# A change to a kernel

A Trainium2 kernel in Tile. Each change is traced through the code before it is run; then its result is given, and at the end why.

## The reference

~~~python
import jax, jax.numpy as jnp
from jax import lax
import numpy as np
D_MODEL = 1024
BATCH = 1
SEQ = 1024
DEPTH = 2
CHUNK = 64
HEAD_DIM = 64
ATT_HEADS = 6
ATT_WIDTH = ATT_HEADS * HEAD_DIM
ATT_LEFT_CHUNKS = 8
ATT_BAND = (ATT_LEFT_CHUNKS + 1) * CHUNK
REL_CLIP = 128
CONV_WIDTH = D_MODEL // 4
CONV_KERNEL = 31
RET_HEADS = 6
RET_WIDTH = RET_HEADS * HEAD_DIM
D_MIX = ATT_WIDTH + CONV_WIDTH + RET_WIDTH
D_IN = 3 * ATT_WIDTH + 2 * CONV_WIDTH + 4 * RET_WIDTH
SPLITS = (ATT_WIDTH, 2 * ATT_WIDTH, 3 * ATT_WIDTH,
          3 * ATT_WIDTH + 2 * CONV_WIDTH,
          3 * ATT_WIDTH + 2 * CONV_WIDTH + RET_WIDTH,
          3 * ATT_WIDTH + 2 * CONV_WIDTH + 2 * RET_WIDTH,
          3 * ATT_WIDTH + 2 * CONV_WIDTH + 3 * RET_WIDTH)
D_FF = 4 * D_MODEL
ROPE_BASE = 10000.0
EPS = 1e-6
NEG_INF = -1e30
kernel_name = "hybrid_chunk_attn_conv_retention_encoder"
def rms_norm(x, g):
    xf = x.astype(jnp.float32)
    y = xf * lax.rsqrt(jnp.mean(xf * xf, axis=-1, keepdims=True) + EPS)
    return (y * g.astype(jnp.float32)).astype(x.dtype)
def layer_norm(x):
    xf = x.astype(jnp.float32)
    mu = jnp.mean(xf, axis=-1, keepdims=True)
    var = jnp.mean(jnp.square(xf - mu), axis=-1, keepdims=True)
    return (xf - mu) * lax.rsqrt(var + EPS)
def chunk_attention(q, k, v, rel_bias):
    b, s, _ = q.shape
    nc = s // CHUNK
    shp = (b, nc, CHUNK, ATT_HEADS, HEAD_DIM)
    q = q.reshape(shp) * (HEAD_DIM ** -0.5)
    k = k.reshape(shp)
    v = v.reshape(shp)
    pad = ((0, 0), (ATT_LEFT_CHUNKS, 0), (0, 0), (0, 0), (0, 0))
    kp, vp = jnp.pad(k, pad), jnp.pad(v, pad)
    band_idx = jnp.arange(nc)[:, None] + jnp.arange(ATT_LEFT_CHUNKS + 1)[None, :]
    kb = kp[:, band_idx].reshape(b, nc, ATT_BAND, ATT_HEADS, HEAD_DIM)
    vb = vp[:, band_idx].reshape(b, nc, ATT_BAND, ATT_HEADS, HEAD_DIM)
    scores = jnp.einsum('bnqhd,bnkhd->bnhqk', q, kb).astype(jnp.float32)
    qpos = jnp.arange(CHUNK)
    kpos = jnp.arange(ATT_BAND)
    rel = qpos[:, None] + ATT_LEFT_CHUNKS * CHUNK - kpos[None, :]
    rel_idx = jnp.clip(rel, -REL_CLIP, REL_CLIP) + REL_CLIP
    bias = rel_bias[:, rel_idx].astype(jnp.float32)
    key_chunk = jnp.arange(nc)[:, None] + (kpos // CHUNK)[None, :] - ATT_LEFT_CHUNKS
    valid = key_chunk >= 0
    scores = jnp.where(valid[None, :, None, None, :], scores + bias[None, None], NEG_INF)
    p = jax.nn.softmax(scores, axis=-1).astype(v.dtype)
    o = jnp.einsum('bnhqk,bnkhd->bnqhd', p, vb)
    return o.reshape(b, s, ATT_WIDTH)
def conv_module(u, conv_w, conv_b, ln_g, ln_b):
    a, gate = jnp.split(u, 2, axis=-1)
    y = a * jax.nn.sigmoid(gate)
    y = jnp.pad(y, ((0, 0), (CONV_KERNEL - 1, 0), (0, 0)))
    y = lax.conv_general_dilated(y, conv_w[:, None, :], (1,), 'VALID',
                                 dimension_numbers=('NWC', 'WIO', 'NWC'),
                                 feature_group_count=CONV_WIDTH) + conv_b
    y = layer_norm(y) * ln_g.astype(jnp.float32) + ln_b.astype(jnp.float32)
    return jax.nn.silu(y).astype(u.dtype)
def rotary(x, pos):
    half = HEAD_DIM // 2
    inv = 1.0 / (ROPE_BASE ** jnp.linspace(0.0, 1.0, half, dtype=jnp.float32))
    ang = pos[:, None] * inv[None, :]
    cos = jnp.cos(ang)[None, :, None, :]
    sin = jnp.sin(ang)[None, :, None, :]
    x1 = x[..., :half].astype(jnp.float32)
    x2 = x[..., half:].astype(jnp.float32)
    out = jnp.concatenate([x1 * cos - x2 * sin, x2 * cos + x1 * sin], axis=-1)
    return out.astype(x.dtype)
def retention(q, k, v, g):
    b, s, _ = q.shape
    nc = s // CHUNK
    dt = q.dtype
    pos = jnp.arange(s, dtype=jnp.float32)
    q = rotary(q.reshape(b, s, RET_HEADS, HEAD_DIM), pos)
    k = rotary(k.reshape(b, s, RET_HEADS, HEAD_DIM), pos) * (HEAD_DIM ** -0.5)
    shp = (b, nc, CHUNK, RET_HEADS, HEAD_DIM)
    qc, kc, vc = q.reshape(shp), k.reshape(shp), v.reshape(shp)
    log_g = jnp.log1p(-(2.0 ** (-5.0 - jnp.arange(RET_HEADS, dtype=jnp.float32))))
    idx = jnp.arange(CHUNK, dtype=jnp.float32)
    diff = idx[:, None] - idx[None, :]
    intra = jnp.where(diff >= 0, jnp.exp(jnp.maximum(diff, 0.0) * log_g[:, None, None]), 0.0)
    xi = jnp.exp((idx + 1.0)[None, :] * log_g[:, None]).astype(dt)
    zeta = jnp.exp((CHUNK - 1.0 - idx)[None, :] * log_g[:, None]).astype(dt)
    gamma_c = jnp.exp(CHUNK * log_g).astype(dt)
    sc = jnp.einsum('bnihd,bnjhd->bnhij', qc, kc) * intra.astype(dt)
    y_intra = jnp.einsum('bnhij,bnjhe->bnihe', sc, vc)
    kv = jnp.einsum('bnjhd,hj,bnjhe->nbhde', kc, zeta, vc)
    def step(state, kv_n):
        return state * gamma_c[None, :, None, None] + kv_n, state
    _, state_prev = lax.scan(step, jnp.zeros_like(kv[0]), kv)
    y_cross = jnp.einsum('bnihd,hi,nbhde->bnihe', qc, xi, state_prev)
    y = (y_intra + y_cross).reshape(b, s, RET_HEADS, HEAD_DIM)
    y = layer_norm(y).reshape(b, s, RET_WIDTH)
    return (jax.nn.silu(g.astype(jnp.float32)) * y).astype(dt)
def hybrid_layer(x, g_mix_pre, g_mix_post, g_mlp_pre, g_mlp_post, w_in, rel_bias,
                 conv_w, conv_b, conv_ln_g, conv_ln_b, w_out, w_up, w_down):
    h = rms_norm(x, g_mix_pre)
    u = h @ w_in
    aq, ak, av, cu, rq, rk, rv, rg = jnp.split(u, SPLITS, axis=-1)
    y_att = chunk_attention(aq, ak, av, rel_bias)
    y_conv = conv_module(cu, conv_w, conv_b, conv_ln_g, conv_ln_b)
    y_ret = retention(rq, rk, rv, rg)
    mix = jnp.concatenate([y_att, y_conv, y_ret], axis=-1) @ w_out
    x = x + rms_norm(mix, g_mix_post)
    h = rms_norm(x, g_mlp_pre)
    f = jnp.square(jax.nn.relu(h @ w_up)) @ w_down
    return x + rms_norm(f, g_mlp_post)
def setup_inputs(seed: int = 0) -> dict:
    key = jax.random.key(seed)
    ks = jax.random.split(key, 16)
    f32 = jnp.float32
    def nrm(k, shape, scale):
        return jax.random.normal(k, shape, f32) * scale
    def gain(k, shape):
        return 1.0 + nrm(k, shape, 0.02)
    return {
        "x": nrm(ks[0], (BATCH, SEQ, D_MODEL), 1.0),
        "norm_mix_pre": gain(ks[1], (DEPTH, D_MODEL)),
        "norm_mix_post": gain(ks[2], (DEPTH, D_MODEL)),
        "norm_mlp_pre": gain(ks[3], (DEPTH, D_MODEL)),
        "norm_mlp_post": gain(ks[4], (DEPTH, D_MODEL)),
        "w_in": nrm(ks[5], (DEPTH, D_MODEL, D_IN), D_MODEL ** -0.5),
        "attn_rel_bias": nrm(ks[6], (DEPTH, ATT_HEADS, 2 * REL_CLIP + 1), 0.5),
        "conv_w": nrm(ks[7], (DEPTH, CONV_KERNEL, CONV_WIDTH), CONV_KERNEL ** -0.5),
        "conv_b": nrm(ks[8], (DEPTH, CONV_WIDTH), 0.02),
        "conv_ln_g": gain(ks[9], (DEPTH, CONV_WIDTH)),
        "conv_ln_b": nrm(ks[10], (DEPTH, CONV_WIDTH), 0.02),
        "w_out": nrm(ks[11], (DEPTH, D_MIX, D_MODEL), D_MIX ** -0.5),
        "w_up": nrm(ks[12], (DEPTH, D_MODEL, D_FF), D_MODEL ** -0.5),
        "w_down": nrm(ks[13], (DEPTH, D_FF, D_MODEL), D_FF ** -0.5),
    }
def reference(x, norm_mix_pre, norm_mix_post, norm_mlp_pre, norm_mlp_post, w_in,
              attn_rel_bias, conv_w, conv_b, conv_ln_g, conv_ln_b, w_out, w_up, w_down):
    for l in range(DEPTH):
        x = hybrid_layer(x, norm_mix_pre[l], norm_mix_post[l], norm_mlp_pre[l], norm_mlp_post[l],
                         w_in[l], attn_rel_bias[l], conv_w[l], conv_b[l], conv_ln_g[l],
                         conv_ln_b[l], w_out[l], w_up[l], w_down[l])
    return x
_drawn_inputs = setup_inputs
def setup_inputs(seed=0):
    import zlib
    import numpy as np
    out = dict(_drawn_inputs(seed))
    spreads = {}
    factors = {'norm_mlp_pre': 8.658,
     'norm_mlp_post': 10.132,
     'conv_ln_g': 10.615,
     'conv_ln_b': 10.976,
     'norm_mix_post': 2.976,
     'attn_rel_bias': 2.929}
    for name, (base, spread) in spreads.items():
        noise = np.random.default_rng([zlib.crc32(name.encode()), seed]).standard_normal(out[name].shape)
        drawn = base * np.exp(spread * noise) if base else spread * noise
        out[name] = __import__('jax').numpy.asarray(drawn.astype(out[name].dtype))
    for name, factor in factors.items():
        out[name] = (out[name] * factor).astype(out[name].dtype)
    return out
~~~

## The kernel

This version passes the check below. Parts that the changes do not touch are left out, as marked.

~~~python
from contextlib import ExitStack
import numpy as np
import concourse.bass as bass
import concourse.tile as tile
from concourse import mybir
from concourse._compat import with_exitstack
F32 = mybir.dt.float32
F32R = mybir.dt.float32r
AF = mybir.ActivationFunctionType
ALU = mybir.AluOpType
PSUM = bass.MemoryType.PSUM
DRAM = bass.MemoryType.DRAM
P = 128
S = 1024
D = 1024
NT = S // P
KT = D // P
# ... lines 18 to 23 left out
LAG = 100
LEFTS = [0, 4, 1, 5, 2, 6, 3, 7]
# ... lines 26 to 49 left out
):
    nc = tc.nc
    const = ctx.enter_context(tc.tile_pool(name="const", bufs=1))
    dram = ctx.enter_context(tc.tile_pool(name="dram", bufs=1, space=DRAM))
# ... lines 54 to 69 stand in the diff
        return banks[i]
    ring = ["d", "s", "r"]
    def dense_bank():
        ring.append(ring.pop(0))
        return bank(ring[-1])
    class Block:
        def __init__(self, pool, name, stays):
            self.pool, self.name, self.stays = pool, name, stays
# ... lines 78 to 83 stand in the diff
        return [b[:, 1024 * i:1024 * i + 1024] for i in range(2)]
    def load_const(src, shape, name):
        t = const.tile(shape, F32, name=name)
        nc.sync.dma_start(out=t, in_=src)
# ... lines 88 to 90 left out
    class Weights:
        def __init__(self, blocks):
            self.raw, self.n = quad(blocks[0].tile()), 0
            self.hi, self.lo = [[quad(b.tile(F32R)) for b in blocks[i:i + 2]] for i in (1, 3)]
        def load(self, src, ncols):
            i = self.n % 8
            self.n += 1
            raw, hi, lo = self.raw[:, i % 4, :], self.hi[i // 4][:, i % 4, :], self.lo[i // 4][:, i % 4, :]
            nc.sync.dma_start(out=raw[:, :ncols], in_=src)
            nc.scalar.copy(hi[:, :ncols], raw[:, :ncols])
            nc.vector.tensor_tensor(
                out=lo[:, :ncols], in0=raw[:, :ncols], in1=hi[:, :ncols].bitcast(F32), op=ALU.subtract
            )
            return hi, lo
# ... lines 105 to 113 left out
    def mm3(ps, a_hi, a_lo, b_hi, b_lo, first, last, more=False):
        nc.tensor.matmul(ps, lhsT=a_hi, rhs=b_hi, start=first, stop=False, skip_group_check=more)
        nc.tensor.matmul(ps, lhsT=a_hi, rhs=b_lo, start=False, stop=False, skip_group_check=more)
        nc.tensor.matmul(ps, lhsT=a_lo, rhs=b_hi, start=False, stop=last, skip_group_check=more)
    class HT:
        def __init__(self, blocks):
            self.h = [[quad(blocks[2 * i + j].tile(F32R)) for j in range(2)] for i in range(2)]
            self.l = [[quad(blocks[4 + 2 * i + j].tile(F32R)) for j in range(2)] for i in range(2)]
        def hi(self, half, k):
            return self.h[half][k // 4][:, k % 4, :]
        def lo(self, half, k):
            return self.l[half][k // 4][:, k % 4, :]
        def put(self, half, j, cs, ps):
            hi, lo = self.h[half][j][:, :, cs], self.l[half][j][:, :, cs]
            nc.scalar.copy(hi, ps)
            nc.vector.tensor_tensor(out=lo, in0=ps, in1=hi.bitcast(F32), op=ALU.subtract)
    class Quarters:
# ... lines 131 to 142 stand in the diff
        if xt is None:
            xt = epool.tile([P, D], F32, name="xt")
        n = D // parts
        for c in range(parts):
            nc.sync.dma_start(out=xt[:, c * n:(c + 1) * n], in_=x_src[t * P:(t + 1) * P, c * n:(c + 1) * n])
        return xt
    def prenorm(t, xt, h, gpre, ht, lag, parts=1):
        n = D // parts
        ss = small.tile([P, parts], F32, name=f"ss{parts}")
        for c in range(parts):
            square_sum(ss[:, c:c + 1], xt[:, c * n:(c + 1) * n], h[:, c * n:(c + 1) * n])
        if parts > 1:
            r = rstd_sum(ss)
        else:
            r = rstd_of(ss, 1, float(D), 1.0, EPS)
        for c in range(parts):
# ... lines 159 to 164 stand in the diff
                ps = bank("ot"[j]).rearrange("p (a b) -> p a b", b=P)
                for i in range(4):
                    k = 4 * j + i
                    nc.tensor.transpose(out=ps[:, i, :], in_=h[:, k * P:(k + 1) * P], identity=ident)
            ht.put(half, j, slice(tl * P, (tl + 1) * P), ps)
    def rstd_sum(ss):
        ms = small.tile([P, 1], F32, name="ms2h")
        nc.vector.tensor_scalar(out=ms, in0=ss[:, 0:1], scalar1=ss[:, 1:2], scalar2=1.0 / D,
# ... lines 173 to 177 left out
    def residual(t, xt, zs, ss, gpost, x_dst, pool=None):
        for c in range(2):
            cs = slice(c * 512, (c + 1) * 512)
# ... lines 181 to 185 left out
        for c in range(2):
            cs = slice(c * 512, (c + 1) * 512)
# ... lines 188 to 190 left out
    def load_gain(pool, src, l, name, g=None):
# ... lines 192 to 195 left out
    class Groups(dict):
        def pop(self, key):
            got = dict.pop(self, key)
            return got if isinstance(got[0], tuple) and len(got[0]) == 2 and not isinstance(got[0][1], int) else load_group(got)
# ... lines 200 to 215 left out
    def sub(eng, out, a, b):
        eng.tensor_tensor(out=out, in0=a, in1=b, op=ALU.subtract)
    def add(eng, out, a, b):
        eng.tensor_tensor(out=out, in0=a, in1=b, op=ALU.add)
    def parts_of(raw, hi, lo):
# ... lines 221 to 343 stand in the diff
        KIND = {1: 0, 2: 1, 3: 2, 4: 3, 5: 4, 6: 5, 7: 6}
        SEQ = [1, 6, 2, 5, 7, 3, 4]
        def load_f(i, g):
            b, raw = take()
            nc.sync.dma_start(out=raw.rearrange("p (g n) -> p g n", g=2),
                              in_=fd[KIND[i], 2 * g:2 * g + 2].rearrange("g p n -> p g n"))
            return b, raw
        def load_w(g, j, n):
            b, raw = take()
# ... lines 353 to 358 left out
        def product(ps, f, w, more):
            for t in range(4):
                o = ps[t // 2][:, 512 * (t % 2):512 * (t % 2) + 512]
                ts = slice(t * P, (t + 1) * P)
                for k in range(4):
                    mm3(o, f[0][:, k, ts], f[1][:, k, ts], w[0][:, k, :], w[1][:, k, :], k == 0 and not more, k == 3, more)
# ... lines 365 to 369 left out
        G, fst, wst = {}, {}, {}
        def prepare(n):
# ... lines 372 to 374 left out
            if i == 1:
                G.update({name: load_w(g, j, k) for name, j, k in (("11", 0, 0), ("12", 0, 1), ("22", 1, 1), ("21", 1, 0))})
                raw = G["11"]
# ... lines 378 to 382 left out
            elif i == 4:
                raw = G["21"]
                sub(V, raw[1], raw[1], G["t2"][1])
                give(G["t2"][0])
            else:
                raw = {2: G["21"], 5: G["11"], 7: G["12"], 3: G["22"]}[i]
            wst[n] = stage(raw[1])
            if i not in (1, 2, 6):
                give(raw[0])
            f = load_f(i, g)
            fst[n] = stage(f[1])
# ... lines 394 to 400 stand in the diff
                sets.reverse()
                first, second = sets
            ps = first if i in (1, 2, 7, 4) else second
            product(ps, fst[n][0], wst[n][0], i in (2, 3, 4))
# ... lines 405 to 413 stand in the diff
                for h in range(2):
                    add(V, halves(acc[name])[h], ps[h], halves(acc[name])[h])
            if g == NG - 1 and i == 6:
# ... lines 417 to 430 stand in the diff
            weights.__init__(wb)
            prep_in(l + 1, 0)
            prep_now(("in", l + 1, 0))
        for t in range(NT):
            cs = slice(512 * (t % 4), 512 * (t % 4) + 512)
            z = [acc[name][:, cs] for name in (("c11", "c12") if t < 4 else ("c21", "c22"))]
            xt, h = bufs[2 * (t % 4)], bufs[2 * (t % 4) + 1]
            ss = small.tile([P, 2], F32, name="sss", bufs=NT)
# ... lines 439 to 445 left out
    ht = HT(kept[0:8])
    with tc.tile_pool(name="epi0", bufs=3, reuse_waits="tile") as epool:
        for t in range(NT):
            parts = 2 if t < 2 else 1
            xt = load_x(t, x_in, epool, parts)
            if t == 0:
                gpre = load_gain(epool, g_mix_pre, 0, "gpre")
                ident = load_const(c_ident, [P, P], "ident")
# ... lines 454 to 459 left out
    sin = load_const(c_sin, [P, NT, 32], "sin")
    dec = load_const(c_dec, [P, 3, NT, 4], "dec")
# ... lines 462 to 464 left out
    nc.gpsimd.memset(far[64:P, 0:64], BIG)
    x_cur = x_in
    hblocks, wblocks = kept[0:8], kept[8:13]
# ... lines 468 to 477 stand in the diff
            z0 = {t: kT[1 + i // 2][:, 512 * (i % 2):512 * (i % 2) + 512] for i, t in enumerate(LEFTS[:4])}
            z0.update({t: vf[:, 512 * i:512 * i + 512] for i, t in enumerate(LEFTS[4:])})
            z1 = U.rearrange("p h c -> p (h c)").rearrange("p (z c) -> p z c", z=3)
            sss = [small.tile([P, 2], F32, name="sss", bufs=NT) for _ in range(NT)]
# ... lines 482 to 488 stand in the diff
                    split[t, kh] = mh, ml
                return split[t, kh]
            def out_steps(wt, c, t, z, mq, alloc, tag=None):
                ps = bank(tag) if tag else dense_bank()
                for kh in range(KT // mq):
                    mh, ml = out_split(t, kh, mq, alloc)
                    if kh + 1 < KT // mq:
                        out_split(t, kh + 1, mq, alloc)
                    split.pop((t, kh))
                    for i in range(mq):
                        k = mq * kh + i
                        yield lambda: mm3(ps, mh[:, i, :], ml[:, i, :], wt[k][0], wt[k][1], k == 0, k == KT - 1)
                nc.scalar.copy(z, ps)
                square_sum(sss[t][:, c:c + 1], ps, ps)
            mixer(tc, l, locals_=dict(
                dram=dram, small=small, ident=ident, cos=cos, sin=sin, dec=dec, tri=tri,
                far=far, rel_bias=rel_bias, conv_w=conv_w, conv_p=conv_p, mm3=mm3, rstd_of=rstd_of,
                bank=bank, dense_bank=dense_bank, groups=groups, prep_in=prep_in, prep_out=prep_out, ht=ht, mix=mix,
                mp=mp, kT=kT, V=V, U=U, out_split=out_split, out_steps=out_steps, z0=z0,
            ))
            with tc.tile_pool(name=f"oe{l}", bufs=2, reuse_waits="tile") as epool:
                gpost = load_gain(mp, g_mix_post, l, "ks0", vf[:, 2048:3072])
                gpre = load_gain(mp, g_mlp_pre, l, "ks0")
                quarters = Quarters(hblocks)
                wt = groups.pop(("out", l, 1))
                turns = ["ks1", "ks2"]
                def right_part():
# ... lines 516 to 534 stand in the diff
def mixer(tc, l, locals_):
    nc = tc.nc
    L = locals_
    dram, small, ident = L["dram"], L["small"], L["ident"]
    cos, sin, dec, tri, far = L["cos"], L["sin"], L["dec"], L["tri"], L["far"]
    mm3, rstd_of, groups, prep_in, prep_out = L["mm3"], L["rstd_of"], L["groups"], L["prep_in"], L["prep_out"]
    ht, mix, bank, dense_bank = L["ht"], L["mix"], L["bank"], L["dense_bank"]
    mp, kT, V, U = L["mp"], L["kT"], L["V"], L["U"]
    with ExitStack() as late:
        cpool = tc.alloc_tile_pool(name=f"cv{l}", bufs=2, reuse_waits="tile")
# ... lines 545 to 559 left out
        cw = mp.tile([P, 2, CK], F32, name="cw")
        nc.sync.dma_start(out=cw, in_=L["conv_w"][l])
        cp = mp.tile([P, 2, 3], F32, name="cp")
        nc.sync.dma_start(out=cp, in_=L["conv_p"][l])
        nc.vector.tensor_scalar_mul(cw, cw, 0.5)
        nc.vector.tensor_scalar_mul(cp[:, :, 1:3], cp[:, :, 1:3], 0.5)
        ypad = [cpool.tile([P, CK - 1 + S], F32, name=f"ypad{b}", bufs=1) for b in range(2)]
# ... lines 567 to 573 stand in the diff
            ps = [dense_bank() for _ in cts]
            for k in range(KT):
                for j, ct in enumerate(cts):
                    mm3(ps[j], wt[k][0][:, ct * P:(ct + 1) * P], wt[k][1][:, ct * P:(ct + 1) * P],
                        ht.hi(half, k), ht.lo(half, k), k == 0, k == KT - 1)
            return ps
        def units_N(wt, n, ts):
            ps = [dense_bank() for _ in ts]
            for k in range(KT):
                for j, t in enumerate(ts):
                    half, tl = divmod(t, 4)
# ... lines 585 to 588 left out
        def split_keys(p, src, cs):
# ... lines 590 to 593 left out
            ops = []
            for hh in range(2):
                hs, os = slice(64 * hh, 64 * hh + 64), slice(64 - 64 * hh, 128 - 64 * hh)
                ops += [
# ... lines 598 to 600 left out
                    lambda hs=hs, os=os, hh=hh: nc.vector.tensor_tensor(
                        out=klo[hs, cs], in0=src[hs, :], in1=twin[hh][hs, cs].bitcast(F32), op=ALU.subtract),
                ]
            return ops
        class Att:
            def __init__(self, p, i):
                self.p, self.i = p, i
                self.j0 = max(0, i - 4)
                self.nk = (i - self.j0 + 1) * P
# ... lines 610 to 616 stand in the diff
                    nc.scalar.copy(self.qs[hs, hh, :], q[hs, :])
                    nc.vector.tensor_tensor(out=self.qs[ls, hh, :], in0=q[hs, :],
                                            in1=self.qs[hs, hh, :].bitcast(F32), op=ALU.subtract)
# ... lines 620 to 651 left out
            def turn(self, hh, c):
                nj = self.nk // P
                b0, b1 = ((0, min(nj, 3)), (3, nj))[c]
                if b0 >= b1:
                    return
                sb = self.sb[hh]
                pps = bank("t")
                for j in range(b0, b1):
                    nc.tensor.transpose(out=pps[:, (j - b0) * P:(j - b0 + 1) * P],
                                        in_=sb[:, j * P:(j + 1) * P], identity=ident)
                (nc.vector.tensor_copy if c == hh else nc.scalar.copy)(
                    sb[:, b0 * P:b1 * P], pps[:, 0:(b1 - b0) * P])
            def values(self, hh):
# ... lines 665 to 667 left out
                if hh == 0:
                    self.o = wk.tile([P, P], F32, name="att_o", bufs=3)
                ops = bank("o")[:, 0:64]
                for j in range(nj):
                    nc.tensor.matmul(ops, lhsT=sb[:, j * P:(j + 1) * P],
                                     rhs=V[:, self.j0 + j, h * 64:(h + 1) * 64], start=j == 0, stop=j == nj - 1)
                nc.vector.tensor_scalar(out=self.o[:, 64 * hh:64 * hh + 64], in0=ops, scalar1=self.rden[hh],
                                        scalar2=None, op0=ALU.mult)
# ... lines 676 to 682 stand in the diff
            def tap(k):
                src = v4(ypad[b][:, half * 512 + k:half * 512 + k + 512])
                if k == 0:
                    nc.vector.tensor_scalar(out=acc, in0=src, scalar1=cw[:, b, 0:1], scalar2=cp[:, b, 0:1],
                                            op0=ALU.mult, op1=ALU.add)
                else:
                    nc.vector.scalar_tensor_tensor(out=acc, in0=src, scalar=cw[:, b, k:k + 1], in1=acc,
                                                   op0=ALU.mult, op1=ALU.add)
            for k in range(CK):
                steps.append(lambda k=k: tap(k))
            return steps
# ... lines 694 to 700 stand in the diff
            nc.vector.bn_aggr(mv, st)
            r = rstd_of(mv[:, 1:2], 1, 1.0, 1.0, EPS)
            buf = wk.tile([P, 640], F32, name="sb", bufs=5)
            n, z = buf[:, 0:256], buf[:, 256:512]
            nc.vector.tensor_scalar(out=n, in0=ps, scalar1=mv[:, 0:1], scalar2=r, op0=ALU.subtract, op1=ALU.mult)
            return t, n, z
        def conv_post2(t, n, z):
            ps2 = bank("o")[:, 0:256]
            for b in range(2):
                nc.tensor.transpose(out=ps2[:, b * P:(b + 1) * P], in_=n[:, b * P:(b + 1) * P], identity=ident)
            th = n
            for b in range(2):
# ... lines 713 to 719 stand in the diff
            nc.gpsimd.memset(state[p], 0.0)
        def ret_a(p, t, ps):
            qk0 = wk.tile([P, 256], F32, name="qk0", bufs=1)
            v = wk.tile([P, P], F32, name="rv", bufs=1)
            th = wk.tile([P, P], F32, name="rth", bufs=2)
            sg = th
# ... lines 726 to 757 left out
        def ret_values(p, t, qk, v, sg, qkT, sc):
# ... lines 759 to 780 left out
            for hh in range(2):
                hs = slice(64 * hh, 64 * hh + 64)
                nc.vector.scalar_tensor_tensor(out=y[:, hs], in0=y[:, hs], scalar=mv[:, hh, 0:1], in1=sg[:, hs],
                                               op0=ALU.subtract, op1=ALU.mult)
            y2 = y.rearrange("p (h d) -> p h d", h=2)
            nc.vector.tensor_tensor(out=y2, in0=y2, in1=r.unsqueeze(2).broadcast_to([P, 2, 64]), op=ALU.mult)
            return p, t, y
# ... lines 788 to 794 stand in the diff
            else:
                prep_out(l, 0)
            return groups.pop(("in", l, g))
        def v_units(wt, ts):
            for t0 in ts:
                for j, ps in enumerate(units_N(wt, 384, (t0, t0 + 1))):
                    nc.scalar.copy(V[:, t0 + j, :], ps[:, :384])
        v_units(nxt(0), (0, 2))
        wt = nxt(1)
        for half in range(2):
            for b in range(2):
                pg, pa = units_T(wt, (2 * b, 2 * b + 1), half)
                th = cpool.tile([P, 512], F32, name="gth")
# ... lines 808 to 825 left out
        wt = nxt(2)
        for half in range(2):
# ... lines 828 to 830 left out
        wt = nxt(3)
        for half in range(2):
# ... lines 833 to 836 left out
        wk = late.enter_context(tc.tile_pool(name=f"wk{l}", bufs=2, reuse_waits="tile"))
        atts = [Att(p, i) for p in range(3) for a in range(4) for i in (a, a + 4)]
        rets = [(p, t) for p in range(3) for t in range(NT)]
        N = len(rets)
        wts, parts, convs = {}, {}, {}
# ... lines 842 to 854 left out
            def step(at, fn, m, lim=N):
                if 0 <= m < lim:
                    c.append((at, lambda: fn(m)))
# ... lines 858 to 909 left out
        with tc.manual_schedule(engines={mybir.EngineType.PE}):
# ... lines 911 to 923 left out
    step = i[:, None] + P * np.arange(NT) + 1.0
# ... lines 925 to 947 left out
def kernel(**inputs):
# ... lines 949 to 959 left out
    for name in _ORDER:
        v = np.ascontiguousarray(a[name])
        arrays[f"in_{name}_dram"] = v
        args.append(nc.dram_tensor(f"in_{name}_dram", v.shape, mybir.dt.from_np(v.dtype), kind="ExternalInput").ap())
    args.append(nc.dram_tensor("out_0_dram", (S, D), F32, kind="ExternalOutput").ap())
# ... lines 965 to 968 left out
~~~

## The check

Each version is built for the chip and then run in the instruction-level simulator with its race detector on. The run must end, and the outputs must be finite and agree with the reference within bounds. A version can fail by a data race, a semaphore race, a deadlock, NaN or inf, wrong values, a read of memory that it has not written, or a refusal by the build. The simulator fills memory that was never written with NaN and refuses most reads of bytes that still belong to an earlier tile. Tile gives a tile its slot at its first write; tiles of one tag take their slots in the order in which the code first writes them, while other ready work may be reordered; a deadlock over slots is found when the kernel is built. The race detector takes semaphore waits and drains, with what follows from them, as order. Queue order serves between TensorE's matmuls and transposes, except in the row-tile case below; on another engine it does not order a compute instruction's write after an earlier compute instruction's read, whatever the distance. It also counts as data races, when nothing orders them, two engines on one PSUM bank and 32-partition quadrant, reads included; two matmuls from different row tiles of one tiling mode into one bank and quadrant; and two Pool instructions in which different Q7 cores both read or both write the same 16 partitions, the cores being counted from each operand's start partition. A wait on an engine's compute instruction covers its earlier compute instructions. Most reads of SBUF or PSUM bytes last written under another tensor's name are refused, padding included.

## Change 1, to the kernel above

~~~diff
--- before.py
+++ after.py
@@ -54,16 +54,26 @@
     small = ctx.enter_context(tc.tile_pool(name="small", bufs=4))
     bpool = ctx.enter_context(tc.tile_pool(name="bpool", bufs=1))
     places = {"d": [0, 1], "s": [2, 3], "r": [4, 5], "o": [6], "t": [7]}
-    pool_now = []
-    banks = []
-    def open_psum(n):
-        if pool_now:
-            pool_now.pop().release()
-        pool = tc.alloc_tile_pool(name="psum", bufs=1, space=PSUM, reuse_waits="tile")
-        pool_now.append(pool)
-        return [pool.tile([P, 4096 // n], F32, name=f"pb{n}_{i}") for i in range(n)]
-    banks.extend(open_psum(8))
-    ctx.callback(lambda: pool_now.pop().release())
+    pools, banks = {}, {}
+    def open_psum(order, n):
+        for i in reversed(order):
+            if i in pools:
+                pools.pop(i).release()
+        got = []
+        for i in order:
+            pools[i] = tc.alloc_tile_pool(name=f"psum{i}", bufs=1, space=PSUM, reuse_waits="tile",
+                                          side="left" if i < 2 else "right")
+            got.append([pools[i].tile([P, 1024 // n], F32, name=f"pb{n}_{i}_{j}") for j in range(n)])
+        return got
+    STACKS = ([0, 1], [3, 2])
+    def as_banks():
+        for order in STACKS:
+            for i, pair in zip(order, open_psum(order, 2)):
+                banks[2 * i], banks[2 * i + 1] = pair
+    def as_pairs(which):
+        return [pair[0] for pair in open_psum(STACKS[which], 1)]
+    as_banks()
+    ctx.callback(lambda: [pools[i].release() for i in (1, 0, 2, 3)])
     def bank(tag):
         i = places[tag][0]
         places[tag].append(places[tag].pop(0))
@@ -78,6 +88,16 @@
         def tile(self, dt=F32):
             return self.pool.tile([P, 2048], dt, name=self.name)
     kept = [Block(bpool, f"kb{i}", True) for i in range(13)]
+    kblock = Block(bpool, "kk", True)
+    class Double:
+        def __init__(self, name):
+            self.name = name
+        def tile(self):
+            return bpool.tile([P, 4096], F32, name=self.name)
+        def two(self):
+            t = self.tile()
+            return t[:, 0:2048], t[:, 2048:4096]
+    doubles = Double("ma"), Double("mb")
     def quad(b):
         return b.rearrange("p (a n) -> p a n", a=4)
     def halves(b):
@@ -131,12 +151,18 @@
         def __init__(self, blocks):
             self.raw = {(j, n): blocks[2 * j + n].tile() for j in range(2) for n in range(2)}
             self.parts = {j: [quad(blocks[4 + 2 * j + i].tile(F32R)) for i in range(2)] for j in range(2)}
+            self.t2 = None
         def put(self, half, j, cs, ps):
-            nc.scalar.copy(quad(self.raw[j, half])[:, :, cs], ps)
+            raw = quad(self.raw[j, half])[:, :, cs]
+            nc.scalar.copy(raw, ps)
             if half == 0:
                 hi, lo = [b[:, :, cs] for b in self.parts[j]]
                 nc.scalar.copy(hi, ps)
                 nc.vector.tensor_tensor(out=lo, in0=ps, in1=hi.bitcast(F32), op=ALU.subtract)
+            else:
+                t1 = quad(self.raw[0, 0])[:, :, cs]
+                out, sub = (t1, t1) if j == 0 else (quad(self.t2)[:, :, cs], t1)
+                nc.vector.tensor_tensor(out=out, in0=raw, in1=sub, op=ALU.subtract)
     def square_sum(ss, t, junk):
         nc.scalar.activation(out=junk, in_=t, func=AF.Square, accum_out=ss)
     def load_x(t, x_src, epool, parts=1, xt=None):
@@ -159,6 +185,10 @@
             cs = slice(c * n, (c + 1) * n)
             nc.vector.scalar_tensor_tensor(out=h[:, cs], in0=xt[:, cs], scalar=r, in1=gpre[:, cs],
                                            op0=ALU.mult, op1=ALU.mult)
+        if lag is None:
+            return
+        turn_tile(t, h, ht, lag)
+    def turn_tile(t, h, ht, lag=0):
         half, tl = divmod(t, 4)
         for j in range(2):
             with tc.high_priority(offset=-lag):
@@ -221,123 +251,160 @@
         nc.scalar.copy(hi, raw)
         nc.vector.tensor_tensor(out=lo, in0=raw, in1=hi.bitcast(F32), op=ALU.subtract)
         return hi, lo
-    def feed_up(l, quarters, hb, wb, fb, fd, pairs):
-        R, V = quarters.raw, nc.vector
-        rows = {1: quarters.parts[0], 2: quarters.parts[1]}
-        def moving_sums():
-            t1, t3, t4, t2 = R[0, 0], R[0, 1], R[1, 0], fb[0].tile()
-            sub(V, t1, R[0, 1], R[0, 0])
-            sub(V, t2, R[1, 1], t1)
-            sub(V, t4, R[1, 0], t2)
-            for i, raw, hi, lo in ((6, t2, fb[1], fb[2]), (7, t3, fb[3], fb[4]), (5, t1, fb[5], fb[6]),
-                                   (4, t4, fb[0], hb[1]), (3, R[1, 1], hb[0], hb[2])):
-                if i == 7:
-                    sub(V, t3, R[1, 1], t3)
-                rows[i] = parts_of(quad(raw), quad(hi.tile(F32R)), quad(lo.tile(F32R)))
-        raws = [fb[11], wb[0], fb[10]]
-        ring = [b.tile(F32R) for b in wb[1:4]]
-        s1, s2 = [quad(h) for h in halves(wb[4].tile())]
-        fbufs = {}
-        def fbuf(name):
-            if not fbufs:
-                names = ["u2", "q11", "u3", "q21", "q12", "f1", "f2", "f4"]
-                tiles = [h for b in (fb[7], fb[8], fb[9], hb[3]) for h in halves(b.tile())]
-                fbufs.update(zip(names, tiles))
-            return fbufs[name]
-        a, b, c, d = pairs
-        def turn(ring):
-            ring.append(ring.pop(0))
-            return ring[-1]
-        def load(q):
-            out = []
+    class FeedUp:
+        def __init__(self, l, quarters, wb, fd):
+            self.l, self.quarters, self.wb, self.fd = l, quarters, wb, fd
+            self.wring = None
+        def split(self, raw, block):
+            hi, lo = [quad(h) for h in halves(block.tile(F32R))]
+            return parts_of(raw, hi, lo)
+        def fetch(self, raw, j, q):
+            r = quad(raw)
+            nc.sync.dma_start(out=r, in_=w_up[self.l, j * 512:(j + 1) * 512, q * 512:(q + 1) * 512]
+                              .rearrange("(a p) c -> p a c", p=P))
+            return r
+        def weights_a(self):
+            self.mixa = doubles[0].two()
+            self.quarters.t2 = self.mixa[0]
+            self.r = [self.fetch(self.mixa[1], 0, 0)]
+            self.w1 = self.split(self.r[0][:, :, 0:256], self.wb[0])
+        def weights_b(self):
+            self.kraw = kblock.tile()
+            self.r.append(self.fetch(self.kraw, 1, 0))
+        def early(self, pairs):
+            wb, self.z, self.y = self.wb, *pairs
+            self.u = [halves(x) for x in doubles[1].two()]
+            first, second = self.quarters.parts[0], self.quarters.parts[1]
+            tmp = quad(wb[1].tile())
             for j in range(2):
-                r = quad(turn(raws).tile())
-                nc.sync.dma_start(out=r, in_=w_up[l, j * 512:(j + 1) * 512, q * 512:(q + 1) * 512]
-                                  .rearrange("(a p) c -> p a c", p=P))
-                out.append(r)
-            return out
-        def quarters_of(r):
-            return [r[j][:, :, 256 * f:256 * f + 256] for j in range(2) for f in range(2)]
-        def weights_of(i, r):
-            a11, a21, a12, a22 = quarters_of(r)
-            hi, lo = [quad(h) for h in halves(turn(ring))]
-            return parts_of({1: a11, 2: a12, 3: a12, 4: a22, 5: s1, 6: s2, 7: a21}[i], hi, lo)
-        def stationary_sums(r):
-            a11, a21, a12, a22 = quarters_of(r)
-            G = nc.gpsimd
-            add(G, s1, a21, a22)
-            sub(G, s2, s1, a11)
-            sub(G, a21, a11, a21)
-        def last_sum(r):
-            a11, a21, a12, a22 = quarters_of(r)
-            sub(nc.gpsimd, a12, a12, s2)
-        def product(ps, w, rhs, more=False):
+                nc.sync.dma_start(out=tmp[:, :, 256 * j:256 * j + 256],
+                                  in_=w_up[self.l, j * 512:(j + 1) * 512, 512:768].rearrange("(a p) c -> p a c", p=P))
+            self.product(self.z, self.w1, first)
+            nc.scalar.copy(self.u[0][0], self.z)
+            v1 = self.split(tmp[:, :, 0:256], wb[2])
+            yield
+            self.product(self.y, v1, first)
+            nc.scalar.copy(self.u[1][0], self.y)
+            w2 = self.split(self.r[1][:, :, 0:256], wb[4])
+            v2 = self.split(tmp[:, :, 256:512], wb[3])
+            yield
+            for i, (ps, w) in enumerate(((self.z, w2), (self.y, v2))):
+                self.product(ps, w, second, True)
+                self.square(self.u[i][1], ps)
+        def product(self, ps, w, rhs, more=False):
             for k in range(4):
                 for f in range(2):
                     fs = slice(f * P, (f + 1) * P)
                     mm3(ps[:, 512 * f:512 * f + 512], w[0][:, k, fs], w[1][:, k, fs], rhs[0][:, k, :], rhs[1][:, k, :],
                         k == 0 and not more, k == 3, more)
-        def square(x):
-            nc.scalar.activation(out=x, in_=x, func=AF.Relu)
+        def square(self, x, src=None):
+            nc.scalar.activation(out=x, in_=x if src is None else src, func=AF.Relu)
             nc.scalar.activation(out=x, in_=x, func=AF.Square)
-        def keep(kind, q, x):
-            nc.sync.dma_start(out=fd[kind, q], in_=x)
-        r = load(0)
-        for q in range(8):
-            if q == 0:
-                product(a, weights_of(1, r), rows[1])
-                product(c, weights_of(2, r), rows[2])
-                stationary_sums(r)
-                moving_sums()
-                u2, q11, u3, q21, q12, f1, f2, f4 = [fbuf(n) for n in ("u2", "q11", "u3", "q21", "q12", "f1", "f2", "f4")]
-                nc.scalar.copy(u2, a)
-                add(V, q11, c, u2)
-                square(q11)
-                product(b, weights_of(6, r), rows[6])
+        def rest(self, hb, fb, pairs):
+            R, V, G, wb = self.quarters.raw, nc.vector, nc.gpsimd, self.wb
+            x, d = pairs[1], pairs[0]
+            a, b, c = self.y, x, self.z
+            rows = {1: self.quarters.parts[0], 2: self.quarters.parts[1]}
+            product, square = self.product, self.square
+            t1, t2, t3, t4, b22 = R[0, 0], self.quarters.t2, R[0, 1], R[1, 0], R[1, 1]
+            def moving_part(i, raw, hi, lo):
+                rows[i] = parts_of(quad(raw), quad(hi.tile(F32R)), quad(lo.tile(F32R)))
+            def moving(i):
+                if i == 7:
+                    sub(V, t3, b22, t3)
+                moving_part(i, *{6: (t2, fb[0], fb[1]), 7: (t3, fb[2], fb[3]), 5: (t1, fb[5], fb[6]),
+                                 4: (t4, hb[1], hb[3]), 3: (b22, hb[0], wb[1])}[i])
+            ring = [wb[2], wb[0], wb[3]]
+            s1, s2 = [quad(h) for h in halves(fb[4].tile())]
+            raws = [wb[4], self.mixa[1], kblock]
+            def turn(ring):
+                ring.append(ring.pop(0))
+                return ring[-1]
+            def load(q):
+                out = []
+                for j in range(2):
+                    t = turn(raws)
+                    out.append(self.fetch(t.tile() if isinstance(t, Block) else t, j, q))
+                return out
+            def quarters_of(r):
+                return [r[j][:, :, 256 * f:256 * f + 256] for j in range(2) for f in range(2)]
+            def weights_of(i, r):
+                a11, a21, a12, a22 = quarters_of(r)
+                return self.split({1: a11, 2: a12, 3: a12, 4: a22, 5: s1, 6: s2, 7: a21}[i], turn(ring))
+            def stationary_sums(r):
+                a11, a21, a12, a22 = quarters_of(r)
+                add(G, s1, a21, a22)
+                sub(G, s2, s1, a11)
+                sub(G, a21, a11, a21)
+            def last_sum(r):
+                a11, a21, a12, a22 = quarters_of(r)
+                sub(G, a12, a12, s2)
+            def keep(kind, q, x):
+                nc.sync.dma_start(out=self.fd[kind, q], in_=x)
+            r = self.r
+            stationary_sums(r)
+            moving(6)
+            u3, q21 = halves(self.mixa[0])
+            for q in range(8):
+                u2, q11 = self.u[q % 2]
+                if q > 1:
+                    product(a, weights_of(1, r), rows[1])
+                    nc.scalar.copy(u2, a)
+                w = weights_of(6, r)
+                if q == 0:
+                    moving(5)
+                product(b, w, rows[6])
                 add(V, u2, b, u2)
-            else:
-                product(a, weights_of(1, r), rows[1])
-                nc.scalar.copy(u2, a)
-                product(b, weights_of(6, r), rows[6])
-                add(V, u2, b, u2)
-                product(a, weights_of(2, r), rows[2], True)
-                nc.scalar.activation(out=q11, in_=a, func=AF.Relu)
-                nc.scalar.activation(out=q11, in_=q11, func=AF.Square)
-            last_sum(r)
-            keep(0, q, q11)
-            product(c, weights_of(7, r), rows[7])
-            add(V, u3, c, u2)
-            product(d, weights_of(5, r), rows[5])
-            add(V, u3, d, u3)
-            square(u3)
-            keep(3, q, u3)
-            product(c, weights_of(4, r), rows[4], True)
-            add(V, q21, c, u2)
-            square(q21)
-            keep(1, q, q21)
-            product(d, weights_of(3, r), rows[3], True)
-            if q < 7:
-                r = load(q + 1)
-                stationary_sums(r)
-            add(V, q12, d, u2)
-            square(q12)
-            G = nc.gpsimd
-            add(G, f1, q12, u3)
-            keep(4, q, f1)
-            sub(G, f2, f1, q11)
-            keep(5, q, f2)
-            sub(G, q12, q11, q12)
-            keep(6, q, q12)
-            sub(G, f4, q21, f2)
-            keep(2, q, f4)
-        return [raws[0], *hb[4:6], fb[1], fb[2], *hb[6:8], raws[1], fb[3], fb[4], fb[5], fb[6], fb[0], hb[1],
-                raws[2], wb[4], hb[0], hb[2], *wb[1:4], fb[7], fb[8], fb[9], hb[3]]
+                if q > 1:
+                    product(a, weights_of(2, r), rows[2], True)
+                    square(q11, a)
+                last_sum(r)
+                keep(0, q, q11)
+                w = weights_of(5, r)
+                if q == 0:
+                    moving(7)
+                    sub(V, t4, t4, t2)
+                product(d, w, rows[5])
+                add(V, u3, d, u2)
+                w = weights_of(7, r)
+                if q == 0:
+                    moving(3)
+                product(c, w, rows[7])
+                add(V, u3, c, u3)
+                square(u3)
+                keep(3, q, u3)
+                w = weights_of(3, r)
+                if q == 0:
+                    moving(4)
+                    own = halves(hb[2].tile())
+                product(d, w, rows[3], True)
+                q12, f1 = own
+                add(V, q12, d, u2)
+                square(q12)
+                w = weights_of(4, r)
+                product(c, w, rows[4], True)
+                if q < 7:
+                    r = load(q + 1)
+                    stationary_sums(r)
+                add(V, q21, c, u2)
+                square(q21)
+                keep(1, q, q21)
+                add(G, f1, q12, u3)
+                keep(4, q, f1)
+                sub(G, u2, f1, q11)
+                keep(5, q, u2)
+                sub(G, q12, q11, q12)
+                keep(6, q, q12)
+                sub(G, q11, q21, u2)
+                keep(2, q, q11)
+            order = [raws[0], *hb[4:6], fb[0], fb[1], *hb[6:8], fb[4], fb[5], fb[6], raws[1], fb[2], fb[3], ring[0],
+                     hb[0], wb[1], ring[1], hb[1], hb[3], ring[2], raws[2], hb[2]]
+            return [b for b in order if isinstance(b, Block)]
     def feed_down(l, free, fd, x_src, x_dst, last, pairs):
         V = nc.vector
         free = list(free)
-        def take(dt=F32, passing=True):
-            i = 0 if passing else next(i for i, b in enumerate(free) if not b.stays)
-            b = free.pop(i)
+        def take(dt=F32):
+            b = free.pop(0)
             return b, b.tile(dt)
         def give(*blocks):
             free.extend(blocks)
@@ -394,7 +461,7 @@
             give(f[0])
         sets = [pairs[2:4], pairs[0:2]]
         prepare(0)
-        acc = {}
+        acc, begun = {}, set()
         for n, (g, i) in enumerate(steps):
             prepare(n + 1)
             if i == 1:
@@ -405,9 +472,14 @@
             give(*wst.pop(n)[1], *fst.pop(n)[1])
             name = {1: "u", 6: "u", 2: "c11", 5: "c22", 7: "c22", 3: "c12", 4: "c21"}[i]
             if name not in acc:
-                own, acc[name] = take(F32, False)
                 if name == "u":
-                    ublock = own
+                    ublock, acc["u"] = take()
+                elif name == "c11":
+                    acc["c11"], acc["c12"] = doubles[0].two()
+                elif name == "c22":
+                    acc["c21"], acc["c22"] = doubles[1].two()
+            if name not in begun:
+                begun.add(name)
                 for h in range(2):
                     nc.scalar.copy(halves(acc[name])[h], ps[h])
             else:
@@ -417,14 +489,14 @@
                 for name in ("c12", "c21", "c22"):
                     add(V, acc[name], acc[name], acc["u"])
                 give(ublock)
-        banks[:] = open_psum(8)
+        as_banks()
         mine = [b for b in free if not b.stays]
         gains, bufs = mine[0].tile(), [h for b in mine[1:5] for h in halves(b.tile())]
         gpost = load_gain(None, g_mlp_post, l, "gpost", halves(gains)[0])
         ht = hb = wb = None
         if not last:
             gpre = load_gain(None, g_mix_pre, l + 1, "gpre", halves(gains)[1])
-            mykept = [b for b in free if b.stays]
+            mykept = [b for b in free if b.stays and b is not kblock]
             assert len(mykept) == len(kept), (len(mykept), len(free))
             hb, wb = mykept[0:8], mykept[8:13]
             ht = HT(hb)
@@ -468,10 +540,9 @@
     for l in range(DEPTH):
         x_mid = dram.tile([S, D], F32, name=f"x_mid{l}")
         x_nxt = out if l == DEPTH - 1 else dram.tile([S, D], F32, name=f"x_nxt{l}")
-        with tc.tile_pool(name=f"mix{l}", bufs=1, reuse_waits="tile") as mixp, \
-                tc.tile_pool(name=f"mx{l}", bufs=1, reuse_waits="tile") as mp:
-            mix = mixp.tile([P, NT, KT, P], F32, name="mix")
-            kT = [None] + [mp.tile([P, S], F32, name=f"kT{p}") for p in (1, 2)]
+        with tc.tile_pool(name=f"mx{l}", bufs=1, reuse_waits="tile") as mp:
+            mix = [b.tile().rearrange("p (t k b) -> p t k b", t=4, b=P) for b in doubles]
+            kT = [None, *halves(kblock.tile())]
             V = mp.tile([P, NT, 384], F32, name="V")
             U = mp.tile([P, HEADS, 256], F32, name="U")
             vf = V.rearrange("p t c -> p (t c)")
@@ -482,7 +553,7 @@
             split = {}
             def out_split(t, kh, mq, alloc):
                 if (t, kh) not in split:
-                    src = mix[:, t, mq * kh:mq * kh + mq, :]
+                    src = mix[t // 4][:, t % 4, mq * kh:mq * kh + mq, :]
                     mh, ml = alloc()
                     nc.scalar.copy(mh, src)
                     nc.vector.tensor_tensor(out=ml, in0=src, in1=mh.bitcast(F32), op=ALU.subtract)
@@ -516,19 +587,38 @@
                     turns.reverse()
                     t = mp.tile([P, 2, 4, P], F32R, name=turns[0])
                     return t[:, 0], t[:, 1]
-                for t in range(NT):
-                    z = [z0[t], z1[:, t % 3, :]]
-                    for step in out_steps(wt, 1, t, z[1], 4, right_part):
-                        step()
+                fd = dram.tile([7, 8, P, 1024], F32, name=f"fd{l}")
+                up = FeedUp(l, quarters, wblocks, fd)
+                ring[:] = ["s", "r", "d"]
+                normed = {}
+                def finish(t, z):
                     xt = load_x(t, x_cur, epool)
                     residual(t, xt, z, sss[t], gpost, x_mid)
-                    h = epool.tile([P, D], F32, name="h")
-                    prenorm(t, xt, h, gpre, quarters, LAG)
+                    normed[t] = epool.tile([P, D], F32, name="h")
+                    prenorm(t, xt, normed[t], gpre, quarters, None)
+                with tc.manual_schedule(engines={mybir.EngineType.PE}):
+                    for t in range(NT):
+                        z = [z0[t], z1[:, t % 3, :]]
+                        for step in out_steps(wt, 1, t, z[1], 4, right_part):
+                            step()
+                        if t >= 2:
+                            turn_tile(t - 2, normed.pop(t - 2), quarters)
+                        if t == 4:
+                            up.weights_a()
+                        if t == 6:
+                            up.weights_b()
+                        finish(t, z)
+                    early = up.early(as_pairs(0))
+                    for t in (6, 7):
+                        next(early)
+                        turn_tile(t, normed.pop(t), quarters)
+                    for _ in early:
+                        pass
         with tc.tile_pool(name=f"ff{l}", bufs=1, reuse_waits="tile") as fpool:
-            fb = [Block(fpool, f"fb{i}", False) for i in range(12)]
-            fd = dram.tile([7, 8, P, 1024], F32, name=f"fd{l}")
-            pairs = open_psum(4)
-            order = feed_up(l, quarters, hblocks, wblocks, fb, fd, pairs)
+            fb = [Block(fpool, f"fb{i}", False) for i in range(7)]
+            late = as_pairs(1)
+            order = up.rest(hblocks, fb, late)
+            pairs = [up.y, late[1], up.z, late[0]]
             last = l == DEPTH - 1
             hblocks, wblocks, ht = feed_down(l, order, fd, x_mid, x_nxt, last, pairs)
         x_cur = x_nxt
@@ -567,7 +657,7 @@
         for b in range(2):
             nc.gpsimd.memset(ypad[b][:, 0:CK - 1], 0.0)
         def rows(k, half):
-            return mix[:, 4 * half:4 * half + 4, k, :]
+            return mix[half][:, :, k, :]
         def v4(ap):
             return ap.rearrange("p (a b) -> p a b", b=P)
         def units_T(wt, cts, half):
@@ -610,7 +700,7 @@
                 self.sb, self.mn, self.rden = [None, None], [None, None], [None, None]
                 self.o = None
             def queries(self):
-                q = mix[:, self.i, 5 + self.p, :]
+                q = mix[self.i // 4][:, self.i % 4, 5 + self.p, :]
                 self.qs = wk.tile([P, 2, P], F32R, name="qs")
                 for hh in range(2):
                     hs, ls = slice(64 * hh, 64 * hh + 64), slice(64 - 64 * hh, 128 - 64 * hh)
@@ -676,7 +766,7 @@
             def out(self):
                 ops = bank("o")[:, 0:P]
                 nc.tensor.transpose(out=ops, in_=self.o, identity=ident)
-                nc.scalar.copy(mix[:, self.i, 5 + self.p, :], ops)
+                nc.scalar.copy(mix[self.i // 4][:, self.i % 4, 5 + self.p, :], ops)
         def conv_taps(b, half):
             steps = []
             acc = rows(b, half)
@@ -694,7 +784,7 @@
         def conv_post(t):
             ps = bank("o")[:, 0:256]
             for b in range(2):
-                nc.tensor.transpose(out=ps[:, b * P:(b + 1) * P], in_=mix[:, t, b, :], identity=ident)
+                nc.tensor.transpose(out=ps[:, b * P:(b + 1) * P], in_=mix[t // 4][:, t % 4, b, :], identity=ident)
             st = small.tile([P, 6], F32, name="cst")
             mv = small.tile([P, 2], F32, name="cmv")
             nc.vector.bn_stats(st, ps)
@@ -713,7 +803,7 @@
                 nc.scalar.activation(out=z[:, b * P:(b + 1) * P], in_=ps2[:, b * P:(b + 1) * P], func=AF.Identity,
                                      scale=cp[:, b, 1:2], bias=cp[:, b, 2:3])
             nc.scalar.activation(out=th, in_=z, func=AF.Tanh)
-            nc.vector.scalar_tensor_tensor(out=mix[:, t, 0:2, :], in0=v4(th), scalar=1.0, in1=v4(z),
+            nc.vector.scalar_tensor_tensor(out=mix[t // 4][:, t % 4, 0:2, :], in0=v4(th), scalar=1.0, in1=v4(z),
                                            op0=ALU.add, op1=ALU.mult)
         state = [mp.tile([P, P], F32, name=f"state{p}") for p in range(3)]
         for p in range(3):
@@ -788,7 +878,7 @@
         def ret_out(p, t, y):
             ops = bank("r")[:, 0:P]
             nc.tensor.transpose(out=ops, in_=y, identity=ident)
-            nc.scalar.copy(mix[:, t, 2 + p, :], ops)
+            nc.scalar.copy(mix[t // 4][:, t % 4, 2 + p, :], ops)
         def nxt(g):
             if g + 1 < 8:
                 prep_in(l, g + 1)
~~~

### Trace

1. Hunks in order.
- PSUM: one pool of eight banks becomes four two-bank pools, 0 and 1 on the left, 3 and 2 on the right. `as_banks` fills `banks`; `as_pairs` makes [P,1024] tiles.
- New tags in `bpool`: "kk" (8 KiB), "ma" and "mb" (16 KiB each).
- `Quarters.put` computes t1 and t2 for half 1. `prenorm` is split from `turn_tile`.
- `feed_up` becomes `FeedUp`: `weights_a`, `weights_b`, `early` and `rest`, with a new block plan.
- `feed_down`: `take` loses its flag, c11 to c22 live in the doubles, `begun` marks first use, and `kblock` is left out of `mykept`.
- Main loop: mix is two tiles, kT lives in `kblock`, turns lag by two tiles under a PE manual schedule, early products follow, and fb shrinks to 7.
- The mix indexing hunks become `mix[t // 4][:, t % 4, ...]`.

2. PSUM pools. Eight banks of 2 KiB, as the Trainium skill's PSUM page gives them, equal 4 pools × 2 × 2 KiB. `open_psum([0,1])` releases 1 then 0; `open_psum([3,2])` releases 2 then 3; the callback uses (1,0,2,3). Each side is last-in first-out. `banks[2 * i], banks[2 * i + 1]` fills 0 to 3, then 6, 7, 4, 5, so all eight names in `places` exist. A [P,512] F32 tile is one bank.

3. Does `as_pairs(0)` take banks still needed? It reopens pools 0 and 1, the banks of "d" and "s". After `ring[:] = ["s", "r", "d"]`, `dense_bank` rotates first and returns s, r, d, s, r, d, s, r for t = 0..7. All their reads are traced before the release. The turns of tiles 6 and 7 afterwards use `bank("ot"[j])`, banks 6 and 7 of pool 3, which is untouched until `as_pairs(1)`, traced after the last turn.

4. Space. Mixer phase: mix 32 KiB and kT 8 KiB leave, and 40 KiB joins `bpool`. Feed phase in bytes: before, 13·8192 + 12·8192 = 204800; after, 13·8192 + 8192 + 2·16384 + 7·8192 = 204800. Equal. The opening phase adds 40 KiB to three-buffer tiles of a few 4 KiB tags, below the feed phase's scale.

5. "ma" turnover. mix[0] holds t = 0..3. `weights_a` runs at t == 4 after `out_steps` for t = 4, and `out_split` prefetches only `kh + 1` of the same t. The column-0 pass is traced inside `mixer`. The DMA into `mixa[1]` therefore waits only for earlier reads of mix[0]. `mix[1]` turns into `self.u` after t = 7. No later line names either mix tile.

6. "kk" turnover. z0 places LEFTS[:4] = 0, 4, 1, 5 in kT[1] and kT[2]. `finish(5, z)` is the last reader. `weights_b` is called at t == 6, after it. `finish(6)` and `finish(7)` read `vf`. Closed.

7. Weight blocks. `Weights` uses wb[0] for raw and wb[1:5] for hi and lo. At t = 4 only wb[0] is taken, by `self.w1`, and raw is idle once `groups.pop(("out", l, 1))` has loaded. wb[1] (tmp), wb[2] (v1), wb[4] (w2) and wb[3] (v2) are taken in `early`, after the last out matmul of t = 7. The split halves are [P,4,256], matching `raw[:, :, 0:256]`.

8. Is t2 set before its first write? `turn_tile(4)` comes at t = 6, and `self.quarters.t2 = self.mixa[0]` at t = 4. For j = 0, t1 = R01 − R00 in place; for j = 1, t2 = R11 − t1 on the same columns `cs`. R00's half-0 columns were written by turns 0..3, at t = 2..5. These agree with the removed `sub(V, t1, R[0, 1], R[0, 0])` and `sub(V, t2, R[1, 1], t1)`. The new operands are SBUF on VectorE, and only ScalarE reads `ps` in half 1.

9. The h slots: `bufs=2`. At t, `turn_tile(t - 2)` precedes the allocation of h[t], so h[t−1] and h[t] fill two slots. After t = 7, h[6] and h[7] remain and are turned between the early products. Does the fixed PE order close a cycle? PE runs out(t), turn(t−2); of PE's items, h[t−2] depends on out(t−2) and earlier ones only. Then z product, turn 6, y product, turn 7, second products. Each waits on earlier PE work, DMA, ACT or DVE work that waits on no later PE item. There is no cycle.

10. Early arithmetic. q = 0: z = a11·first, copied to u2, then `product(self.z, w2, second, True)` adds a12·second, and q11 is its squared relu. q = 1: columns 512:768 for row blocks j = 0 and 1 are a11 and a12 of that q. With `more`, start is false everywhere; bits set by the first product keep adding, as the Trainium skill's PSUM page describes for a matmul without `first_mm`. The ScalarE read between them is ordered through the shared tile.

11. `rest`, pairs. `late` = [pool 3, pool 2]; x = pool 2, d = pool 3, a = y, c = z. All four are distinct.
q = 0: s1 = a21+a22, s2 = s1−a11, a21 = a11−a21; w6 goes to wb[2], w5 to wb[0], w7 to wb[3], w3 to wb[2], w4 to wb[0]. Each ring block returns after the product that read it has been traced.
u3 = d + u2, then + c: the same sum as c + u2 + d. q12 = p5+p3+u2 and q21 = p7+p4+u2 as before. The ending writes u2 = f1−q11, q12 = q11−q12, q11 = q21−u2, which matches the removed f2, q12 and f4.

12. Moving blocks, the riskiest reuse. hb0 = t1, hb1 = t3, hb2 = t4, hb3 = b22. `moving(5)` reads t1, then `moving(3)` puts hi in hb0; its lo goes to wb[1], whose tmp was consumed by v1 and v2. `moving(7)` reads t3 and b22, `moving(3)` reads b22, and then `moving(4)` writes hb1 and hb3. `own` in hb2 follows `moving(4)`, the last t4 read. `mixa[0]` becomes u3 and q21: the first write, `add(V, u3, d, u2)`, follows `sub(V, t4, t4, t2)` and `moving(6)` in the same tile, so the dependency is tracked. `sub(V, t4, t4, t2)` also comes before `moving(4)`. Closed.

13. Raw blocks. load(1): wb[4], mixa[1]; load(2): kk, wb[4]; load(3): mixa[1], kk; period three, so load(7): wb[4], mixa[1]. Each load stands after `weights_of(4, r)`, the last use of the old r. `raws` ends as [kk, wb[4], mixa[1]]; the `isinstance` filter drops the last. u[q % 2] is rewritten at q + 2 after its keep DMA in the same tile, so a wait follows.

14. `feed_down`. The free list holds kk, eight hb, five wb and seven fb: 21. Formerly 25 with five accumulators leaves 20; now 21 with one leaves 20. c11 and c12 take "ma", c21 and c22 take "mb", both after `rest`'s last accesses. At i = 5 both mb names enter `acc`; `begun` still makes the first write of c21 at i = 4 a copy, so no unwritten add occurs. `mykept` counts 13 and `mine` has 7 ≥ 5.

15. Next layer: kT and mix are fresh tiles of kk, ma and mb after the epilogue's reads. `mix[half][:, :, k, :]` is [P,4,P], as `rows` was. Lines left out that might still index mix cannot be judged; every printed use is converted.

16. Weighing. No certain fault appears. The riskiest access is the reuse of t1, t3 and b22 blocks by `moving`, closed by the order moving(5), (7), (3), (4). What remains uncertain is the builder's handling of two-sided PSUM pools and hidden mix uses. The forecast is a pass.

Verdict before the run: it passes the check (chance of passing: 83 in 100).

### Result

The version passed the check. It also gave the right result on a Trainium2 chip.

## Why change 1 passed

A near version gave wrong values:

~~~text
output 0 (1, 1024, 1024): relative error 8.710e-01 (under 2e-2 is asked for); farthest at (0, 492, 635): 37.29413986206055 for -54.377586364746094
~~~

From that version to this one:

~~~diff
--- before.py
+++ after.py
@@ -313,6 +313,4 @@
                 if i == 7:
                     sub(V, t3, b22, t3)
-                elif i == 4:
-                    sub(V, t4, t4, t2)
                 moving_part(i, *{6: (t2, fb[0], fb[1]), 7: (t3, fb[2], fb[3]), 5: (t1, fb[5], fb[6]),
                                  4: (t4, hb[1], hb[3]), 3: (b22, hb[0], wb[1])}[i])
@@ -366,4 +364,5 @@
                 if q == 0:
                     moving(7)
+                    sub(V, t4, t4, t2)
                 product(d, w, rows[5])
                 add(V, u3, d, u2)
~~~

The riskiest place is the second use of "ma". `self.quarters.t2 = self.mixa[0]` keeps t2 there, and `u3, q21 = halves(self.mixa[0])` later hands the same bytes to results. At q = 0 the first of these writes is `add(V, u3, d, u2)`. The last reader of t2 is `sub(V, t4, t4, t2)`, which the passing version places after `moving(7)` and before that add; `moving(6)` has already split t2 into fb blocks.

The near version ran the subtraction inside `moving(4)`, under `elif i == 4`. That call comes after u3 has been written, summed and squared, so half of t2's 2048 columns held u3. t4 became R[1, 0] minus a mixture, and `rows[4]` was wrong for all eight q. Both values share one tile, so the late read is ordered and its bytes are written: neither a race nor an unwritten read arises, only finite wrong numbers. The message, relative error 8.710e-01 with 37.29 for -54.38, fits this, and the two versions differ only in where that subtraction stands. The deciding rule comes from the code: the order of the lines fixes which value a shared buffer holds.

The trace in hindsight. The forecast was right. Step 12 decided it: it sets `add(V, u3, d, u2)` after `sub(V, t4, t4, t2)` and `moving(6)`, exactly the order the near version lacked. Recounted: 204800 bytes before and after, 21 free blocks against 25, 20 left either way, and `raws` ending as kk, wb[4], mixa[1]. Step 16 named the t1, t3 and b22 blocks as the riskiest, though the near run broke on t2, which step 12 had closed. Step 4's opening-phase space was an estimate resting on left-out lines, and step 15 left unprinted uses of mix open; the result settles both, and with them the doubt about two-sided PSUM pools.

To carry over. When a change gives an operand's buffer to a later result within one tile, list every reader of the old value, including sums formed late, and check that each stands before the first new write; ordered accesses to one tile still give wrong values if the read comes second.
